# Moving the MOBA key transpose from the tensor engine to vector-engine 32x32 blocks plus GpSimd block copies, staged in the post-norm gain buffer

A Trainium2 kernel in raw Bass, reviewed for correctness before it was run.

## The reference

~~~python
import jax, jax.numpy as jnp
from jax import lax
import numpy as np
D_MODEL = 1024
BATCH = 1
SEQ = 256
DEPTH = 2
HEAD_DIM = 64
MOBA_HEADS = 8
SWA_HEADS = 8
SWA_KV_HEADS = 2
MOBA_WIDTH = MOBA_HEADS * HEAD_DIM
SWA_WIDTH = SWA_HEADS * HEAD_DIM
SWA_KV_WIDTH = SWA_KV_HEADS * HEAD_DIM
MIX_WIDTH = MOBA_WIDTH + SWA_WIDTH
IN_WIDTH = 3 * MOBA_WIDTH + SWA_WIDTH + 2 * SWA_KV_WIDTH
MOBA_BLOCK = 256
MOBA_TOPK = 3
MOBA_Q_CHUNK = 32
SWA_WINDOW = 128
D_FF = -(-8 * D_MODEL // (3 * 256)) * 256
ROPE_THETA = 10000.0
EPS = 1e-6
NEG_INF = -1e30
SPLIT_OFFSETS = [MOBA_WIDTH, 2 * MOBA_WIDTH, 3 * MOBA_WIDTH,
                 3 * MOBA_WIDTH + SWA_WIDTH, 3 * MOBA_WIDTH + SWA_WIDTH + SWA_KV_WIDTH]
kernel_name = "hymba_moba_swa_sink_sandwich_trunk"
def rms_norm(x, g):
    xf = x.astype(jnp.float32)
    y = xf * lax.rsqrt(jnp.mean(xf * xf, axis=-1, keepdims=True) + EPS)
    return (y * g.astype(jnp.float32)).astype(x.dtype)
def rope_tables(seq):
    inv = 1.0 / (ROPE_THETA ** (jnp.arange(0, HEAD_DIM, 2, dtype=jnp.float32) / HEAD_DIM))
    ang = jnp.arange(seq, dtype=jnp.float32)[:, None] * inv[None, :]
    return jnp.cos(ang), jnp.sin(ang)
def apply_rope(x, cos, sin):
    x1, x2 = jnp.split(x.astype(jnp.float32), 2, axis=-1)
    c = cos[None, :, None, :]
    s = sin[None, :, None, :]
    return jnp.concatenate([x1 * c - x2 * s, x2 * c + x1 * s], axis=-1).astype(x.dtype)
def moba_attention(q, k, v):
    b, s, h, d = q.shape
    nb = -(-s // MOBA_BLOCK)
    pad = nb * MOBA_BLOCK - s
    scale = d ** -0.5
    qh = jnp.transpose(q, (0, 2, 1, 3))
    def to_blocks(a):
        a = jnp.pad(jnp.transpose(a, (0, 2, 1, 3)), ((0, 0), (0, 0), (0, pad), (0, 0)))
        return a.reshape(b, h, nb, MOBA_BLOCK, d)
    kb, vb = to_blocks(k), to_blocks(v)
    k_mean = jnp.mean(kb.astype(jnp.float32), axis=3)
    q_blk = jnp.arange(s) // MOBA_BLOCK
    gate = jnp.einsum('bhtd,bhnd->bhtn', qh.astype(jnp.float32), k_mean)
    fully_past = jnp.arange(nb)[None, :] < q_blk[:, None]
    gate = jnp.where(fully_past, gate, -jnp.inf)
    n_sel = min(MOBA_TOPK, nb)
    _, sel = lax.top_k(gate, n_sel)
    nc = s // MOBA_Q_CHUNK
    def to_chunks(a):
        a = a.reshape(a.shape[:2] + (nc, MOBA_Q_CHUNK) + a.shape[3:])
        return jnp.moveaxis(a, 2, 0)
    bi = jnp.arange(b)[:, None, None, None]
    hi = jnp.arange(h)[None, :, None, None]
    def chunk_fn(args):
        qc, selc, ci = args
        t = ci * MOBA_Q_CHUNK + jnp.arange(MOBA_Q_CHUNK)
        blk = t[0] // MOBA_BLOCK
        ks = kb[bi, hi, selc]
        vs = vb[bi, hi, selc]
        valid = jnp.arange(n_sel) < blk
        lp = jnp.einsum('bhcd,bhcjkd->bhcjk', qc, ks,
                        preferred_element_type=jnp.float32) * scale
        lp = jnp.where(valid[None, None, None, :, None], lp, NEG_INF)
        lp = lp.reshape(b, h, MOBA_Q_CHUNK, n_sel * MOBA_BLOCK)
        k_own = lax.dynamic_index_in_dim(kb, blk, axis=2, keepdims=False)
        v_own = lax.dynamic_index_in_dim(vb, blk, axis=2, keepdims=False)
        lo = jnp.einsum('bhcd,bhkd->bhck', qc, k_own,
                        preferred_element_type=jnp.float32) * scale
        kpos = blk * MOBA_BLOCK + jnp.arange(MOBA_BLOCK)
        lo = jnp.where(kpos[None, :] <= t[:, None], lo, NEG_INF)
        p = jax.nn.softmax(jnp.concatenate([lp, lo], axis=-1), axis=-1)
        pp = p[..., :n_sel * MOBA_BLOCK].reshape(b, h, MOBA_Q_CHUNK, n_sel, MOBA_BLOCK)
        po = p[..., n_sel * MOBA_BLOCK:]
        return (jnp.einsum('bhcjk,bhcjkd->bhcd', pp.astype(v.dtype), vs)
                + jnp.einsum('bhck,bhkd->bhcd', po.astype(v.dtype), v_own))
    o = lax.map(chunk_fn, (to_chunks(qh), to_chunks(sel), jnp.arange(nc)))
    o = jnp.moveaxis(o, 0, 2).reshape(b, h, s, d)
    return jnp.transpose(o, (0, 2, 1, 3))
def swa_sink_attention(q, k, v, sinks):
    b, s, hq, d = q.shape
    hkv = k.shape[2]
    g = hq // hkv
    w = SWA_WINDOW
    nblk = s // w
    scale = d ** -0.5
    qb = q.reshape(b, nblk, w, hkv, g, d)
    def band(a):
        ab = a.reshape(b, nblk, w, hkv, d)
        prev = jnp.pad(ab, ((0, 0), (1, 0), (0, 0), (0, 0), (0, 0)))[:, :-1]
        return jnp.concatenate([prev, ab], axis=2)
    kb, vb = band(k), band(v)
    logits = jnp.einsum('bnqhgd,bnphd->bhgnqp', qb, kb,
                        preferred_element_type=jnp.float32) * scale
    qpos = jnp.arange(nblk)[:, None, None] * w + jnp.arange(w)[None, :, None]
    kpos = jnp.arange(nblk)[:, None, None] * w - w + jnp.arange(2 * w)[None, None, :]
    diff = qpos - kpos
    mask = (diff >= 0) & (diff < w) & (kpos >= 0)
    logits = jnp.where(mask, logits, NEG_INF)
    sink = jnp.broadcast_to(sinks.astype(jnp.float32).reshape(hkv, g)[None, :, :, None, None, None],
                            logits.shape[:-1] + (1,))
    p = jax.nn.softmax(jnp.concatenate([logits, sink], axis=-1), axis=-1)[..., :-1]
    o = jnp.einsum('bhgnqp,bnphd->bnqhgd', p.astype(v.dtype), vb)
    return o.reshape(b, s, hq, d)
def hybrid_layer(x, cos, sin, w_in, b_in, w_out, g_attn_pre, g_attn_post, g_moba_out,
                 g_swa_out, sinks, g_ffn_pre, g_ffn_post, w_gate, w_up, w_down):
    b, s, _ = x.shape
    h = rms_norm(x, g_attn_pre)
    proj = jnp.einsum('bsd,de->bse', h, w_in) + b_in
    mq, mk, mv, sq, sk, sv = jnp.split(proj, SPLIT_OFFSETS, axis=-1)
    mq = apply_rope(mq.reshape(b, s, MOBA_HEADS, HEAD_DIM), cos, sin)
    mk = apply_rope(mk.reshape(b, s, MOBA_HEADS, HEAD_DIM), cos, sin)
    mv = mv.reshape(b, s, MOBA_HEADS, HEAD_DIM)
    sq = apply_rope(sq.reshape(b, s, SWA_HEADS, HEAD_DIM), cos, sin)
    sk = apply_rope(sk.reshape(b, s, SWA_KV_HEADS, HEAD_DIM), cos, sin)
    sv = sv.reshape(b, s, SWA_KV_HEADS, HEAD_DIM)
    mo = rms_norm(moba_attention(mq, mk, mv).reshape(b, s, MOBA_WIDTH), g_moba_out)
    so = rms_norm(swa_sink_attention(sq, sk, sv, sinks).reshape(b, s, SWA_WIDTH), g_swa_out)
    mix = jnp.concatenate([mo, so], axis=-1)
    x = x + rms_norm(jnp.einsum('bse,ed->bsd', mix, w_out), g_attn_post)
    h = rms_norm(x, g_ffn_pre)
    f = jax.nn.silu(jnp.einsum('bsd,df->bsf', h, w_gate)) * jnp.einsum('bsd,df->bsf', h, w_up)
    x = x + rms_norm(jnp.einsum('bsf,fd->bsd', f, w_down), g_ffn_post)
    return x
def setup_inputs(seed: int = 0) -> dict:
    key = jax.random.key(seed)
    ks = jax.random.split(key, 16)
    f32 = jnp.float32
    def nrm(k, shape, scale):
        return jax.random.normal(k, shape, f32) * scale
    def gain(k, width):
        return 1.0 + 0.05 * jax.random.normal(k, (DEPTH, width), f32)
    return {
        "x": jax.random.normal(ks[0], (BATCH, SEQ, D_MODEL), f32),
        "w_in": nrm(ks[1], (DEPTH, D_MODEL, IN_WIDTH), D_MODEL ** -0.5),
        "b_in": nrm(ks[2], (DEPTH, IN_WIDTH), 0.02),
        "w_out": nrm(ks[3], (DEPTH, MIX_WIDTH, D_MODEL), MIX_WIDTH ** -0.5),
        "g_attn_pre": gain(ks[4], D_MODEL),
        "g_attn_post": gain(ks[5], D_MODEL),
        "g_moba_out": gain(ks[6], MOBA_WIDTH),
        "g_swa_out": gain(ks[7], SWA_WIDTH),
        "attn_sinks": nrm(ks[8], (DEPTH, SWA_HEADS), 0.5),
        "g_ffn_pre": gain(ks[9], D_MODEL),
        "g_ffn_post": gain(ks[10], D_MODEL),
        "w_gate": nrm(ks[11], (DEPTH, D_MODEL, D_FF), D_MODEL ** -0.5),
        "w_up": nrm(ks[12], (DEPTH, D_MODEL, D_FF), D_MODEL ** -0.5),
        "w_down": nrm(ks[13], (DEPTH, D_FF, D_MODEL), D_FF ** -0.5),
    }
def reference(x, w_in, b_in, w_out, g_attn_pre, g_attn_post, g_moba_out, g_swa_out,
              attn_sinks, g_ffn_pre, g_ffn_post, w_gate, w_up, w_down):
    cos, sin = rope_tables(x.shape[1])
    for i in range(DEPTH):
        x = hybrid_layer(x, cos, sin, w_in[i], b_in[i], w_out[i], g_attn_pre[i], g_attn_post[i],
                         g_moba_out[i], g_swa_out[i], attn_sinks[i], g_ffn_pre[i], g_ffn_post[i],
                         w_gate[i], w_up[i], w_down[i])
    return x
_drawn_inputs = setup_inputs
def setup_inputs(seed=0):
    import zlib
    import numpy as np
    out = dict(_drawn_inputs(seed))
    spreads = {}
    factors = {'attn_sinks': 3.348}
    for name, (base, spread) in spreads.items():
        noise = np.random.default_rng([zlib.crc32(name.encode()), seed]).standard_normal(out[name].shape)
        drawn = base * np.exp(spread * noise) if base else spread * noise
        out[name] = __import__('jax').numpy.asarray(drawn.astype(out[name].dtype))
    for name, factor in factors.items():
        out[name] = (out[name] * factor).astype(out[name].dtype)
    return out
~~~

## The kernel before

This version passed the check below.

Parts that the change does not touch are left out, as marked.

~~~python
from contextlib import ExitStack
import concourse.bass as bass
from concourse import mybir
F32 = mybir.dt.float32
F32R = mybir.dt.float32r
BF16 = mybir.dt.bfloat16
ACT = mybir.ActivationFunctionType
ALU = mybir.AluOpType
AX = mybir.AxisListType
P = 128
D = 1024
T = 2
SEQ = P * T
HEAD = 64
HEADS = 8
GROUP = HEADS * HEAD
KV = 2 * HEAD
IN = 4 * GROUP + 2 * KV
FF = 2816
BANK = 512
SCALE = HEAD ** -0.5
EPS = 1e-6
NEG = -1e30
MOBA, SWA = 0, 1
BLOCK = 2048
BLOCKS = [("in", 0, 8, 3 * GROUP + GROUP, 256)]
for col in (3 * GROUP, GROUP, 0, 2 * GROUP):
    BLOCKS += [("in", k, 4, col, BANK) for k in (0, 4)]
FIRST_OUT = len(BLOCKS)
BLOCKS += [("out", k, 4, col, BANK) for k in (4, 0) for col in (0, BANK)]
FIRST_FFN = len(BLOCKS)
FFN_CHUNKS = -(-FF // BANK)
# ... lines 33 to 35 left out
FIRST_DOWN = len(BLOCKS)
KF = FF // P
KF_OWN = 20
BLOCKS += [("down", k, 2, 0, D) for k in range(0, KF, 2)]
NB = len(BLOCKS)
PROJ_COLS = [(4 * GROUP, 256), (3 * GROUP, BANK), (GROUP, BANK), (0, BANK), (2 * GROUP, BANK)]
EARLY = {0: ((0, 2), (2, 4), (4, 8)), 1: ((0, 2), (2, 4))}
RAW = 3
SLOTS = 4
SKIP_AT = 38
# ... lines 46 to 64 left out
ROUNDS = [(0, (0, 1, 2, 3)), (1, (0, 1)), (1, (2, 3))]
# ... lines 66 to 78 left out
HOLDS = [[] for _ in range(8)]
# ... lines 80 to 86 left out
    for t in range(T):
        HOLDS[2 - 2 * t].append(("gate", c, t))
        HOLDS[3 - 2 * t].append(("up", c, t))
for c in range(2):
    HOLDS[2 + c].append(("down", 0, c))
    HOLDS[c].append(("down", 1, c))
for j in range(2):
    HOLDS[4 + j].append(("ht", 0, j, 1))
    for g in (SWA, MOBA):
        for r in range(3):
            HOLDS[4 + j] += [("scores", g, r, j), ("pt", g, r, j)]
    HOLDS[4 + j].append(("ht", 1, j, 1))
HOLDS[6] += [("ht", 0, 0, 0), ("qk", 0, 0), ("qk", 1, 0), ("qk", 0, 1), ("qk", 1, 1), ("qk", 2, 0), ("qk", 2, 1),
             ("qk", 3, 0), ("qk", 3, 1), ("mix", SWA, 0), ("mix", SWA, 1), ("mix", MOBA, 0), ("mix", MOBA, 1),
             ("ht", 1, 0, 0)]
HOLDS[7] += [("ht", 0, 1, 0), ("pv", SWA, 0), ("pv", SWA, 1), ("pv", MOBA, 0), ("pv", MOBA, 1), ("ht", 1, 1, 0)]
BANK_OF = {name: b for b in range(8) for name in HOLDS[b]}
def trunk(nc, x_in, b_in, g_attn_pre, g_attn_post, g_moba, g_swa, sinks_in,
          g_ffn_pre, g_ffn_post, w_blocks, cos_in, sin_in, xT_first_in, xT_second_in, out):
    depth = b_in.shape[0]
    with ExitStack() as ctx:
        def sb(name, shape, dt=F32):
            return ctx.enter_context(nc.sbuf_tensor(name, shape, dt))
        def sem(name):
            return ctx.enter_context(nc.semaphore(name))
        x = sb("x", [P, T, D])
# ... lines 113 to 125 left out
        o = [work[:, 8 + t, :] for t in range(T)]
        roped.update({(0, t): o[t][:, 0:KV] for t in range(T)})
        rope_tmp = work[:, 10, :]
        y = [work[:, 0:2, :], work[:, 4:6, :]]
        work_row = work[:].rearrange("p a n -> p (a n)")
        xT_row = [work_row[:, 4 * BANK - D // P:4 * BANK + D], work_row[:, 4 * BANK + D:4 * BANK + 2 * D]]
        xT = [work_row[:, 4 * BANK + t * D:4 * BANK + (t + 1) * D].rearrange("p (k n) -> p k n", n=P) for t in range(T)]
        gT = work_row[:, 4 * BANK - D // P:4 * BANK]
        still = work[:, 9, :].bitcast(BF16)
        silu = [work[:, 6 + t, :] for t in range(T)]
        f = [work[:, 8 + t, :] for t in range(T)]
        squares = [work[:, 2 + t, :] for t in range(T)]
        crossed = [work[:, 4 + t, :] for t in range(T)]
        v = {MOBA: sb("v_moba", [P, T, GROUP]), SWA: sb("v_swa", [P, T, KV])}
        qT = {g: sb(f"qT_{g}", [P, 4, SEQ]) for g in (MOBA, SWA)}
        kT = {MOBA: sb("kT_0", [P, 4, SEQ]), SWA: sb("kT_1", [P, 1, SEQ])}
        ident = sb("ident", [P, P])
        masks = sb("masks", [P, 4, P], BF16)
        cos = sb("cos", [P, T, HEAD // 2])
        sin = sb("sin", [P, T, HEAD // 2])
        sinks = sb("sinks", [P, 2, 4])
        neg_max = sb("neg_max", [P, 2, T, 2, 4])
        row_sum = sb("row_sum", [P, 2, T, 2, 4])
        top = sb("top", [P, 2, 4])
        sink_exp = sb("sink_exp", [P, 2, 4])
# ... lines 151 to 157 left out
        bank = [ctx.enter_context(nc.psum_tensor(f"bank{b}", [P, BANK], F32)) for b in range(8)]
# ... lines 159 to 187 left out
        rstd_y_ready = sem("rstd_y_ready")
        rotated = sem("rotated")
        max_ready = sem("max_ready")
        sink_arg_ready = sem("sink_arg_ready")
        sink_exp_ready = sem("sink_exp_ready")
        probsT_used = sem("probsT_used")
        o_ready = sem("o_ready")
        rstd_o_ready = sem("rstd_o_ready")
        o_scaled = sem("o_scaled")
        eps_added = sem("eps_added")
        half_ready = sem("half_ready")
        squares_ready = [sem(f"squares_ready{t}") for t in range(T)]
        crossed_in = [sem(f"crossed_in{t}") for t in range(T)]
        f_hi_ready = sem("f_hi_ready")
        f_lo_ready = sem("f_lo_ready")
        pool_step = sem("pool_step")
        dve_step = sem("dve_step")
        HELD = [Order(names) for names in HOLDS]
        RAW_IN = [Order([b for b in range(NB) if slot(b, RAW) == n]) for n in range(RAW)]
        USED = Order([b for b in range(NB) if not completes(b, T - 1)])
        tiles = [(ph, t) for ph in range(2) for t in range(T)]
        X_READY, ROWS, SQ_X, R_X, R_Y = (Order(tiles) for _ in range(5))
        SQ_Y = Order([(ph, t, c) for ph, t in tiles for c in range(2)])
        groups = [(SWA, 0), (SWA, 1), (MOBA, 0), (MOBA, 1)]
        O_READY, R_O, O_SCALED = (Order(groups) for _ in range(3))
        later = [(1, 1), (2, 0), (2, 1), (3, 0), (3, 1)]
        turns = [(0, 0), (1, 0), (0, 1)] + later
        def turned(L, key):
            return len(turns) * L + turns.index(key) + 1
        rounds = [(g, r) for g in (SWA, MOBA) for r in range(3)]
        MAX = Order(rounds)
        PV = Order([(g, r, j) for g, r in rounds for j in range(2) if r == 1 or j == 0])
        SINK_ARG, SINK_EXP = Order([0, 1]), Order([0, 1])
        HIT = Order([("ht", 0, 0, 0), ("ht", 0, 0, 1), ("ht", 0, 1, 0), ("ht", 0, 1, 1), ("mix", SWA, 0),
                     ("mix", SWA, 1), ("mix", MOBA, 0), ("mix", MOBA, 1), ("ht", 1, 0, 0), ("ht", 1, 0, 1),
                     ("ht", 1, 1, 0), ("ht", 1, 1, 1)])
        F_PARTS = Order([(c, t) for c in range(FFN_CHUNKS) for t in range(T)])
# ... lines 225 to 244 left out
        def tokens(t):
            return slice(t * P, (t + 1) * P)
        def broadcast(row, width):
            return row.rearrange("(a n) -> a n", a=1).broadcast_to([P, width])
        block = ctx.enter_context(nc.Block())
        @block.sync
        def _(sp):
            def place_free(sem, count):
                sp.wait_ge(sem, count)
                sp.sem_inc(places_free, 1)
            def load_block(L, b, wait=True):
                r = slot(b, RAW)
                if wait:
                    place_free(lo_ready, L * NB + before(b, RAW) + 1)
                sp.dma_start(raw[:, r, :], w_blocks[L, b]).then_inc(raw_in[r], 16)
            def load_bias(L, ci):
                col, n = PROJ_COLS[ci]
                sp.dma_start(bias[:, ci % 2, 0:n], broadcast(b_in[L, col:col + n], n)).then_inc(bias_in[ci % 2], 16)
            def load_sinks(L):
                sp.dma_start(sinks[:].rearrange("p j i -> p (j i)"), broadcast(sinks_in[L], HEADS)
# ... lines 265 to 268 left out
            def load_part(b, p):
                cols = early_cols(b, p)
                sp.dma_start(raw[:, b, cols], w_blocks[0, b, :, cols]).then_inc(part_in.get((b, p), raw_in[b]), 16)
            sp.dma_start(xT_row[0], xT_first_in).then_inc(xT_in_done[0], 16)
            load_part(0, 0)
            load_part(0, 1)
            sp.dma_start(xT_row[1], xT_second_in).then_inc(xT_in_done[1], 16)
            load_part(0, 2)
            load_part(1, 0)
            load_part(1, 1)
            load_block(0, 2, wait=False)
            load_bias(0, 0)
            sp.dma_start(cos[:], cos_in.rearrange("(t p) n -> p t n", p=P)).then_inc(tables_in, 16)
            sp.dma_start(sin[:], sin_in.rearrange("(t p) n -> p t n", p=P)).then_inc(tables_in, 16)
            sp.dma_start(x[:, 0, :], x_in[0, 0:P, :]).then_inc(x_in_done[0], 16)
            load_block(0, 3)
            sp.dma_start(x[:, 1, :], x_in[0, P:SEQ, :]).then_inc(x_in_done[1], 16)
            load_sinks(0)
            load_bias(0, 1)
            for L in range(depth):
                for b in range(RAW + 1, NB):
                    load_block(L, b)
                    if b == 6:
                        place_free(rows_ready, ROWS.done(L, (0, 1)))
                        sp.dma_start(gain_a[:, 0:GROUP], broadcast(g_moba[L], GROUP)).then_inc(gain_a_in, 16)
                        sp.dma_start(gain_a[:, GROUP:D], broadcast(g_swa[L], GROUP)).then_inc(gain_a_in, 16)
                        sp.dma_start(gain_b[:], broadcast(g_attn_post[L], D)).then_inc(gain_b_in, 16)
                    if b == 7:
                        projected(L, 0, 1)
                        load_bias(L, 2)
                    if b == 9:
                        projected(L, 1, 1)
                        load_bias(L, 3)
                    if b == 11:
                        projected(L, 2, 1)
                        load_bias(L, 4)
                    if b == 15:
                        projected(L, 4, 1)
                        sp.dma_start(gain_ffn, broadcast(g_ffn_pre[L], D)).then_inc(gain_ffn_in, 16)
                    if b == 24:
                        place_free(x_ready, X_READY.done(L, (0, 1)))
                        sp.dma_start(gain_b[:], broadcast(g_ffn_post[L], D)).then_inc(gain_b_in, 16)
                if L < depth - 1:
                    following = L + 1
                    place_free(rows_ready, ROWS.done(L, (1, 1)))
                    sp.dma_start(gain_a[:], broadcast(g_attn_pre[following], D)).then_inc(gain_a_in, 16)
                    load_bias(following, 0)
                    load_bias(following, 1)
                    load_sinks(following)
                    for b in range(RAW + 1):
                        load_block(following, b)
            sp.wait_ge(x_ready, X_READY.done(depth - 1, (1, 0)))
            sp.dma_start(out[0, tokens(0), :], x[:, 0, :]).then_inc(out_done, 16)
            for c in range(2):
                sp.wait_ge(half_ready, c + 1)
                cols = slice(c * BANK, (c + 1) * BANK)
                sp.dma_start(out[0, tokens(1), cols], x[:, 1, cols]).then_inc(out_done, 16)
            sp.wait_ge(out_done, 16 * 3)
        @block.gpsimd
        def _(pool):
# ... lines 329 to 331 left out
            for t in range(T):
# ... lines 333 to 340 left out
                pool.sem_inc(rows_ready, 1)
            nc.gpsimd.memset(ident[:], 0.0).then_inc(const_ready, 1)
            nc.gpsimd.memset(masks[:], 0.0).then_inc(const_ready, 1)
            nc.gpsimd.memset(minus_half, -0.5).then_inc(const_ready, 1)
            nc.gpsimd.memset(eps, EPS).then_inc(const_ready, 1)
            pool.wait_ge(const_ready, 4)
            nc.gpsimd.affine_select(out=ident[:], in_=ident[:], compare_op=ALU.not_equal, fill=1.0, base=0,
                                    pattern=[[-1, P]], channel_multiplier=1).then_inc(const_ready, 1)
# ... lines 349 to 353 left out
            PER_LAYER = 12
            n_step = [0]
            def link(L, ins):
                n_step[0] += 1
                ins.then_inc(pool_step, 1)
                pool.wait_ge(pool_step, n_step[0])
            def rms_x(L, ph, t):
                pool.wait_ge(squares_x, SQ_X.done(L, (ph, t)))
                nc.gpsimd.tensor_tensor(ss_x[:, t:t + 1], ss_x[:, t:t + 1], eps, ALU.add).then_inc(eps_added, 1)
                pool.wait_ge(eps_added, R_X.done(L, (ph, t)))
                nc.gpsimd.tensor_tensor(rstd_x[:, t:t + 1], ss_x[:, t:t + 1], minus_half, ALU.pow
                                        ).then_inc(rstd_x_ready, 1)
                R_X.tick((ph, t))
            def rms_y(L, ph, t):
                pool.wait_ge(squares_y, SQ_Y.done(L, (ph, t, 0)))
                link(L, nc.gpsimd.tensor_tensor(ss_y[:, t, 0:1], ss_y[:, t, 0:1], eps, ALU.add))
                pool.wait_ge(squares_y, SQ_Y.done(L, (ph, t, 1)))
                link(L, nc.gpsimd.tensor_tensor(ss_y[:, t, 0:1], ss_y[:, t, 0:1], ss_y[:, t, 1:2], ALU.add))
                nc.gpsimd.tensor_tensor(rstd_y[:, t:t + 1], ss_y[:, t, 0:1], minus_half, ALU.pow
                                        ).then_inc(rstd_y_ready, 1)
                R_Y.tick((ph, t))
            def rms_o(L, g, t):
                b = BANK_OF["pv", g, t]
                pool.wait_ge(drained[b], HELD[b].done(L, ("pv", g, t)) + 1)
                link(L, nc.gpsimd.tensor_tensor(ss_o[:, t:t + 1], ss_o[:, t:t + 1], eps, ALU.add))
                nc.gpsimd.tensor_tensor(rstd_o[:, t:t + 1], ss_o[:, t:t + 1], minus_half, ALU.pow
                                        ).then_inc(rstd_o_ready, 1)
                R_O.tick((g, t))
            def exchange(L, c, t):
                pool.wait_ge(squares_ready[t], f_count(L, c))
                if L or c:
                    pool.wait_ge(f_lo_ready, F_PARTS.before(L, (c, t)) - 1)
                n = 32 * f_blocks(c)
                for i in range(4):
                    for j in range(4):
                        ins = nc.gpsimd.tensor_copy(crossed[t][32 * j:32 * j + 32, i * n:(i + 1) * n],
                                                    squares[t][32 * i:32 * i + 32, j * n:(j + 1) * n])
                ins.then_inc(crossed_in[t], 1)
            pool.wait_ge(const_ready, 8)
            rms_x(0, 0, 0)
            rms_x(0, 0, 1)
            for L in range(depth):
                rms_o(L, SWA, 0)
                rms_o(L, SWA, 1)
                rms_o(L, MOBA, 0)
                rms_o(L, MOBA, 1)
                rms_y(L, 0, 0)
                rms_x(L, 1, 0)
                rms_y(L, 0, 1)
                rms_x(L, 1, 1)
                for c in range(FFN_CHUNKS):
                    for t in range(T):
                        exchange(L, c, t)
                rms_y(L, 1, 0)
                if L < depth - 1:
                    rms_x(L + 1, 0, 0)
# ... lines 410 to 414 left out
        def _(act):
            def hi(L, b, wait=True):
# ... lines 417 to 421 left out
                elif completes(last % NB, T - 1):
                    name = completes(last, T - 1)[-1]
                    act.wait_ge(full[BANK_OF[name]], HELD[BANK_OF[name]].done(L, name))
                elif wait:
                    act.wait_ge(block_used, USED.done(L, last % NB) + (USED.n if last >= 0 else 0))
# ... lines 427 to 441 left out
            def hiT(L, name):
                b = BANK_OF[name]
                dst, k, nk, t = transposed(name)
                act.wait_ge(full[b], HELD[b].done(L, name))
                nc.scalar.activation(dst["h"][:, k:k + nk, tokens(t)],
                                     bank[b][:, 0:nk * P].rearrange("p (k n) -> p k n", k=nk), ACT.Copy
# ... lines 448 to 457 left out
                SQ_X.tick((ph, t))
            def sum_y(L, ph, t, halves=(0, 1)):
                for c in halves:
                    name = ("down" if ph else "out", t, c)
                    b = BANK_OF[name]
                    act.wait_ge(full[b], HELD[b].done(L, name))
                    nc.scalar.activation(y[t][:, c, :], bank[b][:], ACT.Square, scale=D ** -0.5,
                                         accum_out=ss_y[:, t, c:c + 1]).then_inc(squares_y, 1)
                    SQ_Y.tick((ph, t, c))
            def keep_qk(L, ci, t):
                b = BANK_OF["qk", ci, t]
                act.wait_ge(full[b], HELD[b].done(L, ("qk", ci, t)))
                dst = (kT[SWA], qT[SWA], kT[MOBA], qT[MOBA])[ci]
                n = dst.shape[1]
                nc.scalar.activation(dst[:, :, tokens(t)], bank[b][:, 0:n * P].rearrange("p (i n) -> p i n", i=n),
                                     ACT.Copy).then_inc(drained[b], 1)
            def exps(L, g, r):
                t, pairs = ROUNDS[r]
                keys = P * (t + 1)
                act.wait_ge(max_ready, MAX.done(L, (g, r)))
                for j in range(2):
                    if (g, r) != (SWA, 0):
                        pg, pr = rounds[rounds.index((g, r)) - 1]
                        act.wait_ge(full[4 + j], HELD[4 + j].done(L, ("pt", pg, pr, j)))
                    for n, i in enumerate(pairs):
                        last = nc.scalar.activation(probs[:, j, n * keys:(n + 1) * keys],
# ... lines 484 to 487 left out
            def keep_probsT(L, g, r):
                for j in range(2):
                    act.wait_ge(full[4 + j], HELD[4 + j].done(L, ("pt", g, r, j)))
                    if (g, r) != (SWA, 0):
                        pg, pr = rounds[rounds.index((g, r)) - 1]
                        if j == 0 or pr == 1:
                            act.wait_ge(probsT_used, PV.done(L, (pg, pr, j)))
                        else:
                            act.wait_ge(full[7], HELD[7].done(L, ("pv", pg, ROUNDS[pr][0])))
                    nc.scalar.activation(probsT[:, j, :], bank[4 + j][:], ACT.Copy).then_inc(drained[4 + j], 1)
            def sink_exps(L, t):
# ... lines 499 to 506 left out
            def silus(L, c, t):
                n = min(BANK, FF - c * BANK)
                b = BANK_OF["gate", c, t]
                act.wait_ge(full[b], HELD[b].done(L, ("gate", c, t)))
                if c == 0:
                    act.wait_ge(rstd_x_ready, R_X.done(L, (1, t)))
                else:
                    bu = BANK_OF["up", c - 1, t]
                    act.wait_ge(drained[bu], HELD[bu].done(L, ("up", c - 1, t)) + 1)
                nc.scalar.activation(silu[t][:, 0:n], bank[b][:, 0:n], ACT.Silu, scale=rstd_x[:, t:t + 1]
                                     ).then_inc(drained[b], 1)
# ... lines 518 to 530 left out
            act.wait_ge(x_in_done[1], 16)
            act.wait_ge(full[BANK_OF["proj", 0, 0]], HELD[BANK_OF["proj", 0, 0]].done(0, ("proj", 0, 0)))
            sum_x(0, 0, 1)
            for L in range(depth):
# ... lines 535 to 549 left out
                sink_exps(L, 0)
                keep_qk(L, 0, 1)
                keep_probsT(L, SWA, 0)
                after(L, 3)
                keep_qk(L, 1, 1)
                if L:
                    after(L, 4)
                exps(L, SWA, 1)
                if L == 0:
                    after(L, 4)
                sum_o(L, SWA, 0)
                keep_probsT(L, SWA, 1)
                keep_qk(L, 2, 0)
                exps(L, SWA, 2)
                sink_exps(L, 1)
                keep_qk(L, 2, 1)
                keep_probsT(L, SWA, 2)
                after(L, 5)
                keep_qk(L, 3, 0)
                after(L, 6)
                sum_o(L, SWA, 1)
                keep_qk(L, 3, 1)
                exps(L, MOBA, 0)
                hiT(L, ("mix", SWA, 0))
                keep_probsT(L, MOBA, 0)
                after(L, 7)
                exps(L, MOBA, 1)
                hiT(L, ("mix", SWA, 1))
# ... lines 578 to 639 left out
        def _(dve):
            PER_LAYER = 20
# ... lines 642 to 684 left out
            def project(L, ci, t):
# ... lines 686 to 689 left out
                if ci == 0:
                    dve.wait_ge(rstd_x_ready, R_X.done(L, (0, t)))
                dve.wait_ge(full[b], HELD[b].done(L, ("proj", ci, t)))
                dst = v[MOBA][:, t, :] if ci == 4 else stage
                if ci < 4 and (L, ci, t) != (0, 0, 0):
                    dve.wait_ge(rotated, turned(L, (ci, t)) - 1)
                if ci == 0:
                    n = KV
                    nc.vector.scalar_tensor_tensor(v[SWA][:, t, :], bank[b][:, KV:2 * KV], rstd_x[:, t:t + 1],
                                                   bias[:, 0, KV:2 * KV], ALU.mult, ALU.add)
                nc.vector.scalar_tensor_tensor(dst[:, 0:n], bank[b][:, 0:n], rstd_x[:, t:t + 1],
                                               bias[:, ci % 2, 0:n], ALU.mult, ALU.add).then_inc(drained[b], 1)
                if ci < 4:
                    rotate(L, ci, t, n)
            def rotate(L, ci, t, n):
                half = HEAD // 2
                heads = n // HEAD
                b = BANK_OF["proj", ci, t]
                if (L, ci, t) == (0, 0, 0):
                    dve.wait_ge(tables_in, 32)
                if (ci, t) in ((2, 1), (3, 0), (3, 1)):
                    past = {(2, 1): (1, 0), (3, 0): (1, 1), (3, 1): (2, 0)}[ci, t]
                    held = BANK_OF[("qk", *past)]
                    dve.wait_ge(full[held], HELD[held].done(L, ("qk", *past)))
                dve.wait_ge(drained[b], HELD[b].done(L, ("proj", ci, t)) + 1)
                whole = [P, heads, 2, half]
                c = cos[:, t, :].unsqueeze(1).unsqueeze(1).broadcast_to(whole)
                s = sin[:, t, :].unsqueeze(1).unsqueeze(1).broadcast_to(whole)
                straight, crossed = (m[:, 0:n].rearrange("p (h a d) -> p h a d", a=2, d=half)
                                     for m in (stage, rope_tmp))
                nc.vector.tensor_tensor(crossed, straight, s, ALU.mult)
                link(L, nc.vector.tensor_tensor(straight, straight, c, ALU.mult))
                straight, crossed = (m[:, 0:n].rearrange("p (j i d) -> p j i d", j=2, d=HEAD) for m in (stage, rope_tmp))
                dst = roped[ci, t][:, 0:n].rearrange("p (i j d) -> p j i d", j=2, d=HEAD)
                nc.vector.tensor_tensor(dst[:, :, :, 0:half], straight[:, :, :, 0:half], crossed[:, :, :, half:HEAD],
                                        ALU.subtract)
                nc.vector.tensor_tensor(dst[:, :, :, half:HEAD], straight[:, :, :, half:HEAD], crossed[:, :, :, 0:half],
                                        ALU.add).then_inc(rotated, 1)
            def maxima(L, g, r):
                t, pairs = ROUNDS[r]
                n = len(pairs)
                i = slice(pairs[0], pairs[0] + n)
                keys = P * (t + 1)
                if t == 0:
                    mask = masks[:, 1:2, :]
                else:
                    mask = masks[:, 0:2, :] if g == MOBA else masks[:, 2:4, :]
                mask = mask.rearrange("p a n -> p (a n)")
                if g == SWA and r == 0:
                    dve.wait_ge(sinks_loaded, (L + 1) * 16)
                for j in range(2):
                    dve.wait_ge(full[4 + j], HELD[4 + j].done(L, ("scores", g, r, j)))
                    for q, head in enumerate(pairs):
                        own = bank[4 + j][:, q * keys:(q + 1) * keys]
# ... lines 744 to 755 left out
            def normalise(L, g, t):
                b = BANK_OF["pv", g, t]
                sums = row_sum[:, g, t, :, :].rearrange("p j i -> p (j i)")
                dve.wait_ge(full[b], HELD[b].done(L, ("pv", g, t)))
                if g == SWA:
                    dve.wait_ge(sink_exp_ready, SINK_EXP.done(L, t))
# ... lines 762 to 768 left out
            def scale_o(L, g, t):
                if (g, t) == (SWA, 0):
                    dve.wait_ge(gain_a_in, (L * 3 + 2) * 16)
                dve.wait_ge(rstd_o_ready, R_O.done(L, (g, t)))
                nc.vector.scalar_tensor_tensor(o[t], o[t], rstd_o[:, t:t + 1], gain_a[:, g * GROUP:(g + 1) * GROUP],
                                               ALU.mult, ALU.mult).then_inc(o_scaled, 1)
                O_SCALED.tick((g, t))
            def scale_y(L, ph, t):
                for c in range(2):
                    name = ("down" if ph else "out", t, c)
                    b = BANK_OF[name]
                    if (t, c) == (0, 0):
                        dve.wait_ge(gain_b_in, (L * 2 + ph + 1) * 16)
                    dve.wait_ge(squares_y, SQ_Y.done(L, (ph, t, c)))
                    nc.vector.tensor_tensor(y[t][:, c, :], bank[b][:], gain_b[:, c * BANK:(c + 1) * BANK], ALU.mult
# ... lines 784 to 800 left out
            def swiglu(L, c, t):
                n = min(BANK, FF - c * BANK)
                b = BANK_OF["up", c, t]
                dve.wait_ge(full[b], HELD[b].done(L, ("up", c, t)))
                bg = BANK_OF["gate", c, t]
                dve.wait_ge(drained[bg], HELD[bg].done(L, ("gate", c, t)) + 1)
                if c:
                    dve.wait_ge(squares_ready[t], f_count(L, c - 1))
                nc.vector.scalar_tensor_tensor(f[t][:, 0:n], bank[b][:, 0:n], rstd_x[:, t:t + 1], silu[t][:, 0:n],
                                               ALU.mult, ALU.mult).then_inc(drained[b], 1)
            def squares_f(L, c, t):
                b = BANK_OF["up", c, t]
                n = P * f_blocks(c)
                dve.wait_ge(drained[b], HELD[b].done(L, ("up", c, t)) + 1)
                if L or c:
                    dve.wait_ge(crossed_in[t], f_count(L, c) - 1)
# ... lines 817 to 819 left out
            def lo_f(L, c, t):
                dve.wait_ge(f_hi_ready, F_PARTS.done(L, (c, t)))
                nc.vector.tensor_tensor(f_part("l", c, t), f_view(c, t), f_part("h", c, t).bitcast(F32), ALU.subtract
                                        ).then_inc(f_lo_ready, 1)
            nc.vector.memset(still, 0.0).then_inc(still_ready, 1)
            dve.wait_ge(xT_in_done[0], 16)
            loT_early(0, 0)
# ... lines 827 to 836 left out
            for L in range(depth):
                if L == 0:
                    project(L, 0, 0)
                    lo(L, 3)
                    project(L, 1, 0)
                    project(L, 0, 1)
                    after(L, 0)
                    maxima(L, SWA, 0)
                    project(L, 1, 1)
                    after(L, 1)
                    after(L, 2)
                    normalise(L, SWA, 0)
                    maxima(L, SWA, 1)
                    project(L, 2, 0)
                else:
                    project(L, 0, 0)
                    lo(L, 3)
                    loT(L, ("ht", 0, 1, 0))
                    loT(L, ("ht", 0, 1, 1))
                    project(L, 1, 0)
                    project(L, 0, 1)
                    after(L, 0)
                    after(L, 1)
                    maxima(L, SWA, 0)
                    project(L, 1, 1)
                    project(L, 2, 0)
                    after(L, 2)
                    normalise(L, SWA, 0)
                    maxima(L, SWA, 1)
                project(L, 2, 1)
                if L:
                    after(L, 3)
                project(L, 3, 0)
                maxima(L, SWA, 2)
                if L == 0:
                    after(L, 3)
                scale_o(L, SWA, 0)
                after(L, 4)
                project(L, 3, 1)
                normalise(L, SWA, 1)
                after(L, 5)
                maxima(L, MOBA, 0)
                project(L, 4, 0)
# ... lines 880 to 961 left out
        def _(pe):
# ... lines 963 to 970 left out
            def multiply(L, t, b, halves=(0, 1)):
# ... lines 972 to 997 left out
                for k, s, r, name in steps:
# ... lines 999 to 1003 left out
                    if name in final and k == nk - 1 and (s, r) == ("l", "h"):
                        ins.then_inc(full[BANK_OF[name]], 1)
                if t == T - 1 and halves[-1] == 1 and not final:
                    ins.then_inc(block_used, 1)
                    USED.tick(b)
            def early(b, t, p, *products, last=False):
# ... lines 1010 to 1012 left out
                for s, r in products:
                    if (b, p) in hi_part:
                        pe.wait_ge((lo_part if r == "l" else hi_part)[b, p], 1)
                    else:
                        pe.wait_ge(lo_ready if r == "l" else hi_ready, b + 1)
                    for k in range(*EARLY[b][p]):
                        first = k == 0 and (s, r) == ("h", "h")
                        if first:
                            claim(0, name)
                        pe.wait_ge((loT_first if s == "l" else hiT_first)[t], k + 1)
                        ins = nc.tensor.matmul(bank[BANK_OF[name]][:, 0:n], actT[s][:, k, tokens(t)], right[r][:, k, :],
                                               start=first,
                                               stop=last and (s, r) == products[-1] and k == nk - 1)
                return ins
            def warm(n):
                pe.wait_ge(still_ready, 1)
                for _ in range(n):
                    nc.tensor.matmul(bank[5][:], still[:, 0:P], still[:, P:P + BANK], start=True, stop=True)
            def transpose(L, name, src, n):
                out_ = claim(L, name)
                for q in range(n):
                    ins = nc.tensor.transpose(out_[:, q * P:(q + 1) * P], src(q), ident[:])
                ins.then_inc(full[BANK_OF[name]], 1)
            def rows(L, ph, t):
                pe.wait_ge(rows_ready, ROWS.done(L, (ph, t)))
                for half in range(2):
                    transpose(L, ("ht", ph, t, half), lambda q: y[t][:, half, q * P:(q + 1) * P], 4)
            def qk(L, ci, t):
                pe.wait_ge(rotated, turned(L, (ci, t)))
                transpose(L, ("qk", ci, t), lambda q: roped[ci, t][:, q * P:(q + 1) * P], 1 if ci == 0 else 4)
            def scores(L, g, r):
                t, pairs = ROUNDS[r]
                keys = P * (t + 1)
                last_q, last_k = (("qk", 1, t), ("qk", 0, t)) if g == SWA else (("qk", 3, t), ("qk", 2, t))
                for name in (last_q, last_k):
                    landed(L, name)
                for j in range(2):
                    claim(L, ("scores", g, r, j))
                for n, i in enumerate(pairs):
                    for j in range(2):
                        side = slice(j * HEAD, (j + 1) * HEAD)
                        last = n == len(pairs) - 1
                        ins = nc.tensor.matmul(bank[4 + j][:, n * keys:(n + 1) * keys], qT[g][side, i, tokens(t)],
                                               kT[g][side, i if g == MOBA else 0, 0:keys], start=n == 0, stop=last)
                        if last:
                            ins.then_inc(full[4 + j], 1)
            def probs_transposed(L, g, r, j):
                pe.wait_ge(drained[4 + j], HELD[4 + j].done(L, ("scores", g, r, j)) + 1)
                transpose(L, ("pt", g, r, j), lambda q: probs[:, j, q * P:(q + 1) * P], 4)
            def values(L, g, r, j):
# ... lines 1063 to 1081 left out
                if j == 1 and r != 1:
                    ins.then_inc(full[b], 1)
                else:
                    ins.then_inc(probsT_used, 1)
                    PV.tick((g, r, j))
            def mix(L, g, t):
                pe.wait_ge(o_scaled, O_SCALED.done(L, (g, t)))
                transpose(L, ("mix", g, t), lambda q: o[t][:, q * P:(q + 1) * P], 4)
            def f_landed(L, c):
                pe.wait_ge(f_lo_ready, F_PARTS.done(L, (c, T - 1)))
            def rows_landed(L, ph, t):
                for half in range(2):
# ... lines 1094 to 1102 left out
            early(0, 1, 2, hh, hl)
            early(0, 1, 2, lh, last=True).then_inc(full[BANK_OF["proj", 0, 1]], 1)
            early(1, 0, 0, hh, lh)
            early(1, 1, 0, hh, lh)
# ... lines 1107 to 1112 left out
            USED.tick(1)
            pe.wait_ge(const_ready, 8)
            for L in range(depth):
                if L == 0:
# ... lines 1117 to 1143 left out
                multiply(L, 1, 4, (0,))
                probs_transposed(L, SWA, 0, 1)
                qk(L, 1, 1)
                values(L, SWA, 0, 0)
                values(L, SWA, 0, 1)
                multiply(L, 1, 4, (1,))
                scores(L, SWA, 1)
                multiply(L, 0, 5)
                multiply(L, 0, 6, (0,))
                probs_transposed(L, SWA, 1, 0)
                multiply(L, 0, 6, (1,))
                probs_transposed(L, SWA, 1, 1)
                qk(L, 2, 0)
                values(L, SWA, 1, 0)
                values(L, SWA, 1, 1)
                scores(L, SWA, 2)
                multiply(L, 1, 5)
                qk(L, 2, 1)
                multiply(L, 1, 6, (0,))
                probs_transposed(L, SWA, 2, 0)
                probs_transposed(L, SWA, 2, 1)
                multiply(L, 1, 6, (1,))
                values(L, SWA, 2, 0)
                values(L, SWA, 2, 1)
                multiply(L, 0, 7)
                qk(L, 3, 0)
                multiply(L, 0, 8, (0,))
                scores(L, MOBA, 0)
                qk(L, 3, 1)
                multiply(L, 0, 8, (1,))
# ... lines 1174 to 1242 left out
def kernel(**inputs):
# ... lines 1244 to 1265 left out
    args = [nc.dram_tensor("in_" + n, a.shape, mybir.dt.from_np(a.dtype), kind="ExternalInput").ap()
            for n, a in arrays.items()]
    args.append(nc.dram_tensor("out", (1, SEQ, D), F32, kind="ExternalOutput").ap())
# ... lines 1269 to 1272 left out
~~~

## The change

The rotated MOBA keys no longer pass through tensor-engine transposes, PSUM bank 6 and a scalar-engine copy. The vector engine transposes each 32x32 block of `roped[2, t]` into half of `gain_b`, which is idle at that point of the layer. GpSimd then copies the blocks to their final partitions in `kT[MOBA]`. The `g_attn_post` load into `gain_b` moves to after the copies, and two new counting semaphores, `k_squares_ready` and `k_crossed`, order the steps, taking work off the tensor and scalar engines.

~~~diff
--- before.py
+++ after.py
@@ -95,10 +95,9 @@
     for g in (SWA, MOBA):
         for r in range(3):
             HOLDS[4 + j] += [("scores", g, r, j), ("pt", g, r, j)]
     HOLDS[4 + j].append(("ht", 1, j, 1))
-HOLDS[6] += [("ht", 0, 0, 0), ("qk", 0, 0), ("qk", 1, 0), ("qk", 0, 1), ("qk", 1, 1), ("qk", 2, 0), ("qk", 2, 1),
-             ("qk", 3, 0), ("qk", 3, 1), ("mix", SWA, 0), ("mix", SWA, 1), ("mix", MOBA, 0), ("mix", MOBA, 1),
+HOLDS[6] += [("ht", 0, 0, 0), ("qk", 0, 0), ("qk", 1, 0), ("qk", 0, 1), ("qk", 1, 1), ("qk", 3, 0), ("qk", 3, 1), ("mix", SWA, 0), ("mix", SWA, 1), ("mix", MOBA, 0), ("mix", MOBA, 1),
              ("ht", 1, 0, 0)]
 HOLDS[7] += [("ht", 0, 1, 0), ("pv", SWA, 0), ("pv", SWA, 1), ("pv", MOBA, 0), ("pv", MOBA, 1), ("ht", 1, 1, 0)]
 BANK_OF = {name: b for b in range(8) for name in HOLDS[b]}
 def trunk(nc, x_in, b_in, g_attn_pre, g_attn_post, g_moba, g_swa, sinks_in,
@@ -134,8 +133,9 @@
         still = work[:, 9, :].bitcast(BF16)
         silu = [work[:, 6 + t, :] for t in range(T)]
         f = [work[:, 8 + t, :] for t in range(T)]
         squares = [work[:, 2 + t, :] for t in range(T)]
+        k_squares = [gain_b[:, t * GROUP:(t + 1) * GROUP] for t in range(T)]
         crossed = [work[:, 4 + t, :] for t in range(T)]
         v = {MOBA: sb("v_moba", [P, T, GROUP]), SWA: sb("v_swa", [P, T, KV])}
         qT = {g: sb(f"qT_{g}", [P, 4, SEQ]) for g in (MOBA, SWA)}
         kT = {MOBA: sb("kT_0", [P, 4, SEQ]), SWA: sb("kT_1", [P, 1, SEQ])}
@@ -196,8 +196,10 @@
         o_scaled = sem("o_scaled")
         eps_added = sem("eps_added")
         half_ready = sem("half_ready")
         squares_ready = [sem(f"squares_ready{t}") for t in range(T)]
+        k_squares_ready = sem("k_squares_ready")
+        k_crossed = sem("k_crossed")
         crossed_in = [sem(f"crossed_in{t}") for t in range(T)]
         f_hi_ready = sem("f_hi_ready")
         f_lo_ready = sem("f_lo_ready")
         pool_step = sem("pool_step")
@@ -291,9 +293,8 @@
                     if b == 6:
                         place_free(rows_ready, ROWS.done(L, (0, 1)))
                         sp.dma_start(gain_a[:, 0:GROUP], broadcast(g_moba[L], GROUP)).then_inc(gain_a_in, 16)
                         sp.dma_start(gain_a[:, GROUP:D], broadcast(g_swa[L], GROUP)).then_inc(gain_a_in, 16)
-                        sp.dma_start(gain_b[:], broadcast(g_attn_post[L], D)).then_inc(gain_b_in, 16)
                     if b == 7:
                         projected(L, 0, 1)
                         load_bias(L, 2)
                     if b == 9:
@@ -301,8 +302,10 @@
                         load_bias(L, 3)
                     if b == 11:
                         projected(L, 2, 1)
                         load_bias(L, 4)
+                        place_free(k_crossed, T * (L + 1))
+                        sp.dma_start(gain_b[:], broadcast(g_attn_post[L], D)).then_inc(gain_b_in, 16)
                     if b == 15:
                         projected(L, 4, 1)
                         sp.dma_start(gain_ffn, broadcast(g_ffn_pre[L], D)).then_inc(gain_ffn_in, 16)
                     if b == 24:
@@ -388,13 +391,29 @@
                     for j in range(4):
                         ins = nc.gpsimd.tensor_copy(crossed[t][32 * j:32 * j + 32, i * n:(i + 1) * n],
                                                     squares[t][32 * i:32 * i + 32, j * n:(j + 1) * n])
                 ins.then_inc(crossed_in[t], 1)
+            def cross_k(L, t):
+                pool.wait_ge(k_squares_ready, T * L + t + 1)
+                if t == 0:
+                    pool.wait_ge(rstd_x_ready, R_X.done(L, (0, 1)))
+                else:
+                    pool.wait_ge(rstd_o_ready, R_O.done(L, (SWA, 0)))
+                square = k_squares[t].rearrange("p (i c b) -> p i c b", i=4, b=32)
+                for a in range(4):
+                    for c in range(4):
+                        at = t * P + 32 * a
+                        ins = nc.gpsimd.tensor_copy(kT[MOBA][32 * c:32 * c + 32, :, at:at + 32],
+                                                    square[32 * a:32 * a + 32, :, c, :])
+                ins.then_inc(k_crossed, 1)
+                pool.wait_ge(k_crossed, T * L + t + 1)
             pool.wait_ge(const_ready, 8)
             rms_x(0, 0, 0)
             rms_x(0, 0, 1)
             for L in range(depth):
+                cross_k(L, 0)
                 rms_o(L, SWA, 0)
+                cross_k(L, 1)
                 rms_o(L, SWA, 1)
                 rms_o(L, MOBA, 0)
                 rms_o(L, MOBA, 1)
                 rms_y(L, 0, 0)
@@ -466,9 +485,9 @@
                     SQ_Y.tick((ph, t, c))
             def keep_qk(L, ci, t):
                 b = BANK_OF["qk", ci, t]
                 act.wait_ge(full[b], HELD[b].done(L, ("qk", ci, t)))
-                dst = (kT[SWA], qT[SWA], kT[MOBA], qT[MOBA])[ci]
+                dst = {0: kT[SWA], 1: qT[SWA], 3: qT[MOBA]}[ci]
                 n = dst.shape[1]
                 nc.scalar.activation(dst[:, :, tokens(t)], bank[b][:, 0:n * P].rearrange("p (i n) -> p i n", i=n),
                                      ACT.Copy).then_inc(drained[b], 1)
             def exps(L, g, r):
@@ -558,12 +577,10 @@
                 if L == 0:
                     after(L, 4)
                 sum_o(L, SWA, 0)
                 keep_probsT(L, SWA, 1)
-                keep_qk(L, 2, 0)
                 exps(L, SWA, 2)
                 sink_exps(L, 1)
-                keep_qk(L, 2, 1)
                 keep_probsT(L, SWA, 2)
                 after(L, 5)
                 keep_qk(L, 3, 0)
                 after(L, 6)
@@ -708,10 +725,13 @@
                 if (L, ci, t) == (0, 0, 0):
                     dve.wait_ge(tables_in, 32)
                 if (ci, t) in ((2, 1), (3, 0), (3, 1)):
                     past = {(2, 1): (1, 0), (3, 0): (1, 1), (3, 1): (2, 0)}[ci, t]
-                    held = BANK_OF[("qk", *past)]
-                    dve.wait_ge(full[held], HELD[held].done(L, ("qk", *past)))
+                    if past == (2, 0):
+                        dve.wait_ge(k_squares_ready, T * L + 1)
+                    else:
+                        held = BANK_OF[("qk", *past)]
+                        dve.wait_ge(full[held], HELD[held].done(L, ("qk", *past)))
                 dve.wait_ge(drained[b], HELD[b].done(L, ("proj", ci, t)) + 1)
                 whole = [P, heads, 2, half]
                 c = cos[:, t, :].unsqueeze(1).unsqueeze(1).broadcast_to(whole)
                 s = sin[:, t, :].unsqueeze(1).unsqueeze(1).broadcast_to(whole)
@@ -724,8 +744,11 @@
                 nc.vector.tensor_tensor(dst[:, :, :, 0:half], straight[:, :, :, 0:half], crossed[:, :, :, half:HEAD],
                                         ALU.subtract)
                 nc.vector.tensor_tensor(dst[:, :, :, half:HEAD], straight[:, :, :, half:HEAD], crossed[:, :, :, 0:half],
                                         ALU.add).then_inc(rotated, 1)
+            def square_k(L, t):
+                dve.wait_ge(rotated, turned(L, (2, t)))
+                nc.vector.transpose(k_squares[t], roped[2, t]).then_inc(k_squares_ready, 1)
             def maxima(L, g, r):
                 t, pairs = ROUNDS[r]
                 n = len(pairs)
                 i = slice(pairs[0], pairs[0] + n)
@@ -847,8 +870,9 @@
                     after(L, 2)
                     normalise(L, SWA, 0)
                     maxima(L, SWA, 1)
                     project(L, 2, 0)
+                    square_k(L, 0)
                 else:
                     project(L, 0, 0)
                     lo(L, 3)
                     loT(L, ("ht", 0, 1, 0))
@@ -859,12 +883,14 @@
                     after(L, 1)
                     maxima(L, SWA, 0)
                     project(L, 1, 1)
                     project(L, 2, 0)
+                    square_k(L, 0)
                     after(L, 2)
                     normalise(L, SWA, 0)
                     maxima(L, SWA, 1)
                 project(L, 2, 1)
+                square_k(L, 1)
                 if L:
                     after(L, 3)
                 project(L, 3, 0)
                 maxima(L, SWA, 2)
@@ -1043,10 +1069,13 @@
             def scores(L, g, r):
                 t, pairs = ROUNDS[r]
                 keys = P * (t + 1)
                 last_q, last_k = (("qk", 1, t), ("qk", 0, t)) if g == SWA else (("qk", 3, t), ("qk", 2, t))
-                for name in (last_q, last_k):
-                    landed(L, name)
+                landed(L, last_q)
+                if g == SWA:
+                    landed(L, last_k)
+                else:
+                    pe.wait_ge(k_crossed, T * L + t + 1)
                 for j in range(2):
                     claim(L, ("scores", g, r, j))
                 for n, i in enumerate(pairs):
                     for j in range(2):
@@ -1152,14 +1181,12 @@
                 multiply(L, 0, 6, (0,))
                 probs_transposed(L, SWA, 1, 0)
                 multiply(L, 0, 6, (1,))
                 probs_transposed(L, SWA, 1, 1)
-                qk(L, 2, 0)
                 values(L, SWA, 1, 0)
                 values(L, SWA, 1, 1)
                 scores(L, SWA, 2)
                 multiply(L, 1, 5)
-                qk(L, 2, 1)
                 multiply(L, 1, 6, (0,))
                 probs_transposed(L, SWA, 2, 0)
                 probs_transposed(L, SWA, 2, 1)
                 multiply(L, 1, 6, (1,))
~~~

## The check

The check is the build for the chip, then a run in the instruction-level simulator with its race detector on. The run must end, and the outputs must be finite and agree with the reference within bounds. The ways it can end:

A. it passes
B. a data race: two accesses to the same memory (SBUF, PSUM or DRAM) that nothing orders, a PSUM bank conflict among them
C. a semaphore race: a wait that different increments can meet, or an increment or clear that is not ordered with a wait and can change what the wait sees
D. deadlock or hang: instructions wait on each other for ever, whether the build finds the cycle, the simulator stops, or the run times out
E. NaN or inf turns up in an output or on the way
F. wrong values: finite, but they differ from the reference by more than the check allows
G. a read of memory that was never written or still holds another tile's data, or an access out of bounds
H. the build refuses the kernel: no space, an operand or instruction that the hardware rules do not allow, or a check of the builder such as low-precision accumulation
I. the chip stops the program with an error

## The review, before the run

**Layout.** The Trainium skill (VectorE: DVE Perf Modes) says the vector transpose works on independent 32x32 blocks. With token 32a+s and column 128i+32c+r, `nc.vector.transpose(k_squares[t], roped[2, t])` puts the element at partition 32a+r, column 128i+32c+s. The Pool copy reads `square[32 * a:32 * a + 32, :, c, :]` and writes `kT[MOBA][32 * c:32 * c + 32, :, at:at + 32]`. It therefore lands at partition 32c+r, pair i, token 128t+32a+s. That equals the old `kT[p, i, tok] = roped[tok, 128i+p]`. Both sides are [32, 4, 32] in F32, the 16 copies cover every element, and no rounding enters.

**`gain_b`, three users (least trusted).**
- In layer 0 nothing is loaded there before the vector engine writes it.
- In layer 1 the vector engine has already waited on `gain_b_in` and read the old gains in `scale_y(0, 1, t)`, earlier in its own stream.
- Pool reads after `k_squares_ready >= T*L+t+1`.
- The gain DMA follows `place_free(k_crossed, T * (L + 1))`, which is 2 and then 4, so it follows both transposes and both crossings.
- `scale_y` still waits for 16(2L+ph+1). There are still two loads per layer, in the same order.

**`kT[MOBA]`.**
- Scores round 0 reads tokens 0:128 after `k_crossed >= 2L+1`. Rounds 1 and 2 read all 256 after 2L+2.
- Pool may write tokens 128:256 during round 0; those bytes are disjoint.
- The layer-1 overwrite follows layer-0 scores through PE `full`, then the vector `project`, `k_squares_ready` and Pool.
- Only the last of the 16 copies increments. The Trainium skill (GPSIMD Engine Reference) warns about Pool instructions that read what another core wrote in the one before. None of these copies reads a Pool result. `exchange` already signals from its last copy in the same way.

**Rope buffers.**
- `square_k` waits for `rotated` at 8L+5 and 8L+6, matching `turns`.
- `roped[3, 1]` reuses the (2,0) buffer, and its rotate now waits `k_squares_ready >= T*L+1`.
- (2,1) and (3,0) still wait on `qk` (1,0) and (1,1), which remain.
- Later writers of the (2,1) buffer follow via `k_crossed`, PE and the out projection, or via later vector work.

**Bank 6.** The two `qk` 2 names leave `HOLDS[6]`, the PE calls and the ACT drains together. `full[6]` and `drained[6]` each lose two increments per layer, and the derived counts shrink equally. The order (1,1), (3,0), (3,1) matches the PE program. `scores` and `rotate` no longer look up the removed names.

**Deadlock.**
- `cross_k(L, 0)` waits for `rstd_x_ready >= 4L+2`, which Pool must already have issued, since the layer's first projections need it. `cross_k(L, 1)` waits for 4L+1 on `rstd_o_ready`, issued by the preceding `rms_o(L, SWA, 0)`.
- `square_k(L, 1)` precedes `scale_o(L, SWA, 0)` on the vector engine, so the longer Pool stream closes no cycle.
- SP stalls after block 11. With RAW = 3, loading block 11 already needed the low part of block 8. Crossing t=1 needs the MOBA key blocks 3 and 4, the SWA normalise and `sum_o(L, SWA, 0)`. It needs no block from 12 on.

**Semaphores.** Only the vector engine raises `k_squares_ready`, and only Pool raises `k_crossed`. Both increase monotonically, two per layer, to a total of 4. Pool's waits on its own counters are redundant but can be met.

**Build.**
- Differing start partitions on GpSimd copies match `exchange`.
- A [128, 512] F32 transpose fits the two 512-column halves of `gain_b`.
- What remains open is hidden text: `gain_b` must be defined above `k_squares`, and `roped[2, t]` must be a 512-wide access pattern. The surrounding uses suggest both.

**Numerics and finiteness.** Values are moved, not recomputed, and every scratch byte is written before it is read.

Chances: A 87%, B 4%, C 1%, D 2%, E 0.5%, F 2%, G 1%, H 2%, I 0.5%.

Forecast: A.

## The result

The version passed the check. It also gave the right result on a Trainium2 chip.

## An earlier try

An earlier version of this change failed with a data race:

~~~text
RaceCondition: Serialization hazard (Pool instruction with Q7 core 0 reading SBUF partitions 32-47 then Pool instruction with Q7 core 2 reading SBUF partitions 32-47): the earlier instruction is Pool instruction #25 and engine Pool is only synchronized with Pool instructions through #17 when the current instruction issues; two Q7 cores both reading, or both writing, the same 16 SBUF partitions at the same time can corrupt data and hang the Pool engine (seen on trn2 hardware). Make the Pool engine wait for the earlier instruction's completion before it issues the current one.
Earlier instruction:
I-450 :  PL TensorCopy out=[dt.float32@kT_0_set+98336:[[1024, 32], [256, 4], [1, 32]]] in=[dt.float32@gain_b_set+32864:[[1024, 32], [128, 4], [1, 32]]] 
Current instruction:
I-460 :  PL TensorTensor wait:S[drained7]>=3 out=[dt.float32@norms_set+10:[[16, 128], [1, 1]]] in=[dt.float32@norms_set+10:[[16, 128], [1, 1]], dt.float32@constants_set+1:[[2, 128], [1, 1]]] op=AluOpType.add  update:S[pool_step]++1
~~~

From that version to this one:

~~~diff
--- before.py
+++ after.py
@@ -388,25 +388,30 @@
                     pool.wait_ge(f_lo_ready, F_PARTS.before(L, (c, t)) - 1)
                 n = 32 * f_blocks(c)
                 for i in range(4):
                     for j in range(4):
                         ins = nc.gpsimd.tensor_copy(crossed[t][32 * j:32 * j + 32, i * n:(i + 1) * n],
                                                     squares[t][32 * i:32 * i + 32, j * n:(j + 1) * n])
                 ins.then_inc(crossed_in[t], 1)
             def cross_k(L, t):
                 pool.wait_ge(k_squares_ready, T * L + t + 1)
+                if t == 0:
+                    pool.wait_ge(rstd_x_ready, R_X.done(L, (0, 1)))
+                else:
+                    pool.wait_ge(rstd_o_ready, R_O.done(L, (SWA, 0)))
                 square = k_squares[t].rearrange("p (i c b) -> p i c b", i=4, b=32)
                 for a in range(4):
                     for c in range(4):
                         at = t * P + 32 * a
                         ins = nc.gpsimd.tensor_copy(kT[MOBA][32 * c:32 * c + 32, :, at:at + 32],
                                                     square[32 * a:32 * a + 32, :, c, :])
                 ins.then_inc(k_crossed, 1)
+                pool.wait_ge(k_crossed, T * L + t + 1)
             pool.wait_ge(const_ready, 8)
             rms_x(0, 0, 0)
             rms_x(0, 0, 1)
             for L in range(depth):
                 cross_k(L, 0)
                 rms_o(L, SWA, 0)
                 cross_k(L, 1)
                 rms_o(L, SWA, 1)
                 rms_o(L, MOBA, 0)
~~~

## Which parts matter

Each of these was run through the same check:

- the change without its part at lines 392 to 470 (from `pool.wait_ge(const_ready, 8)`) of the kernel before: deadlocked ("DeadlockException: Deadlock detected! / simulate(): machine quiescent with 23 timeline(s) still parked — deadlock: /   core 0 I-108: parked on SemWait { wait: SyncWait { sync_type: semaphore, id: 170, ant_name: Some("k_crossed"), wait_mode: sem_ge_imm, wait_value: Some(2), wait_reg: None }, receive_overhead_ns: 0 }")

## Why

**The risk that decided it: two Q7 cores on one set of partitions.** The earlier try lacked three waits in `cross_k`, and the race detector refused it. The named pair pins the place.

The earlier instruction writes at `kT_0_set+98336` with a row of 1024, which is partition 96, column 32. It reads `gain_b_set+32864`, which is partition 32, column 96. That gives c = 3, a = 1, t = 0: the eighth of the sixteen copies of `cross_k` with t equal to 0.

The later instruction is a 128-partition add that waits on `drained7` and raises `pool_step`. It is the add of an `rms_o`, and in code order `rms_o(L, SWA, 0)` follows `cross_k(L, 0)`.

The two share no bytes: one reads `gain_b`, the other `norms` and a constant. The tool objects because core 0 reads partitions 32-47 in the copy while core 2 reads the same partitions in the add. In this copy, core 0 serves the first 16 rows of the input, which start at partition 32.

**What closes the far side.** `pool.wait_ge(k_crossed, T * L + t + 1)` after the copies holds Pool until the sixteenth has completed. The Trainium skill (GPSIMD Engine Reference) says an instruction completes when all eight cores are done, and that each core starts the next one only after its own share. One increment on the last copy therefore covers all sixteen.

By the same reading each copy has 32 rows and uses only cores 0 and 1, in the same order. The sixteen then need no waits among themselves, and the detector accepted them.

**What closes the near side.** Before the copies Pool waits for its previous 128-partition instruction (for t = 0 in layer 1 that instruction is in lines left out).
- For t = 1 that is the `ALU.pow` of `rms_o(L, SWA, 0)`, through `pool.wait_ge(rstd_o_ready, R_O.done(L, (SWA, 0)))`. `k_squares_ready` does not imply it: `square_k(L, 1)` comes before `scale_o(L, SWA, 0)` on the vector engine. Dropping this wait alone should give the hazard in the other direction (not run).
- For t = 0 the wait on `rstd_x_ready` looks implied already, since `project(L, 0, 1)` waits for that value and precedes `square_k(L, 0)` (not run).

**`gain_b` and `kT[MOBA]`.** SP waits at b == 11 in `place_free(k_crossed, T * (L + 1))`, for 2 and then 4, before the gain DMA overwrites the staged blocks. Leaving that DMA at b == 6 would let the vector transposes overwrite the gains before `scale_y` reads them (not run). PE waits for 2L+1 before scores round 0 and 2L+2 before the rounds that read all 256 keys.

**The run with a part left out.** With the `cross_k` definition and its calls removed, and the old `dst` line of `keep_qk` back (it picks the same buffers for 0, 1 and 3), one timeline parks on `k_crossed` at 2. In code order PE would first meet `scores(0, MOBA, 0)`, which waits for 1, so the wait for 2 fits SP's at b == 11 in layer 0. The increment it needs was in `cross_k`, and nothing else raises that semaphore. This shows only that the increments are needed.

**Layout.** The printed patterns `[[256, 4], [1, 32]]` and `[[128, 4], [1, 32]]` agree with the index algebra: four pairs of 32 tokens, with partition block c and column block a exchanged. The passing values confirm it.

**Not settled.** The three added waits were not tested one by one. The extra `place_free` also raises `places_free` once more per layer; no printed line waits on that semaphore.

## On a chip

A simulator pass alone leaves open whether the real Q7 cores collide on shared partitions, which the tool message says was seen on trn2 hardware to corrupt data and hang the Pool engine. Here the version also gave the right result on a Trainium2 chip, but one right result does not show which of the three waits the silicon needs.

## The review in hindsight

The forecast was right. The steps that carried it were the block index algebra, the `k_crossed` counts against SP and PE, and the closed list of `gain_b` users.

One step was wrong: "Pool's waits on its own counters are redundant but can be met." The earlier try without these waits failed with a race, so at least one of them carries the pass. The message points at the trailing wait.

The review took the Pool rule as read-after-write only: "None of these copies reads a Pool result." It did not ask which cores touch which partitions when a 32-row copy stands next to a 128-row operation. The code showed the mix: `square[32 * a:32 * a + 32, :, c, :]` beside full-height `ss_o` and `rstd_o` operations.

The comparison with `exchange` covered the position of the increment, not the instruction that follows. By the review's reasoning the earlier, failing version would have been passed too.

## What to carry to other kernels

When a GpSimd instruction reads or writes partitions away from the usual core-to-partition mapping, check the Pool instructions that no wait separates from it for overlap in partitions, even where they share no bytes; the pair named here was not adjacent. Two reads by different Q7 cores of the same 16 partitions were enough for the detector to refuse a kernel. A Pool wait on a semaphore that Pool itself raised is not redundant merely because Pool raised it, since program order does not hold the eight cores together; judge such a wait at both ends of the block of moves.
